# Hybrid transformer layer: windowed attention plus state-space scan, projections, layer norm

A Trainium2 kernel in Tile, and a series of changes to it. Each change is traced through the code, then its result is given.

The input projection runs as a list of jobs, each multiplying a weight block by token blocks with a seven-product block scheme whose operands are split into a high and a low F32R part. Token operands live in one-slot `home` tiles of pool `tp`, while weight operands rotate through the three `w` slots of `wp`, except operand 4 of a narrow job, which has `w4`; Vector, Scalar and GpSimd prepare them, and `after` and `flush` place that work between the matmul groups. Later jobs interleave the convolution and the state-space scan, and a second part runs attention over eight head pairs and then the output projection with `residual`, `add` and `norm`. In that second part finished attention tiles hand their slots, listed in `ring`, to output weights fetched by `load_w`. The compute engines keep the order in which the code issues their work, and semaphores derived from tile accesses order engines and DMAs against each other.

## The inputs

The reference program's inputs, by name, type and shape:

~~~text
x: float32 [1, 2048, 1024]
w_in: float32 [1, 1024, 6672]
conv_w: float32 [1, 4, 1536]
conv_b: float32 [1, 1536]
dt_bias: float32 [1, 16]
a_log: float32 [1, 16]
d_skip: float32 [1, 16]
att_norm_g: float32 [1, 1024]
ssm_norm_g: float32 [1, 1024]
w_out: float32 [1, 2048, 1024]
ln_g: float32 [1, 1024]
ln_b: float32 [1, 1024]
~~~

## The kernel

This version passes the check below. Parts that the changes do not touch are left out, as marked.

~~~python
from contextlib import ExitStack
import numpy as np
import concourse.bass as bass
import concourse.tile as tile
from concourse import mybir
from concourse._compat import with_exitstack
F32 = mybir.dt.float32
F32R = mybir.dt.float32r
AF = mybir.ActivationFunctionType
OP = mybir.AluOpType
PSUM = bass.MemoryType.PSUM
DRAM = bass.MemoryType.DRAM
S = 2048
D = 1024
NR = 16
NJ = 128
BIG = 1.0e30
EPS = 1e-5
RR = [4 * (r % 4) + r // 4 for r in range(NR)]
OPTS = dict(schedule_with_timeline_sim=True)
ALPHA = float(np.float32(2.0 ** 0.25))
@with_exitstack
def hybrid_layer(ctx, tc, xb, xc, w52, wv, wdt, convw, convb, dtb, alog, dskp, gcol, wout,
                 lng, lnb, tabs, cst, out):
    nc = tc.nc
    def dap(t, off, ap):
        return bass.AP(tensor=t.tensor, offset=t.offset + off, ap=ap)
    ORDER = [*range(8, 16), *range(8)]
    consts = ctx.enter_context(tc.tile_pool(name="consts", bufs=1))
    dram = ctx.enter_context(tc.tile_pool(name="scr", bufs=1, space=DRAM))
    def dtile(name, shape):
        return dram.tile(shape, F32, name=name, tag=name)
# ... lines 33 to 49 left out
    ident = consts.tile([128, 128], F32, name="ident")
    one = consts.tile([128, 1], F32, name="one")
    nc.gpsimd.memset(one, 1.0)
    epst = consts.tile([128, 1], F32, name="epst")
    nc.gpsimd.memset(epst, EPS)
    gc = consts.tile([128, 16], F32, name="gc")
    LEFT = ("B11", "T1", "B21", "T2", "B22", "T4", "T3")
    with ExitStack() as c1:
        pp = c1.enter_context(tc.tile_pool(name="pp", bufs=5, space=PSUM))
        ss = c1.enter_context(tc.tile_pool(name="ss", bufs=3, space=PSUM))
        tp = c1.enter_context(tc.tile_pool(name="tp", bufs=1, reuse_waits="tile"))
        T = {}
        def home(nm, x, dt=F32R):
            return tp.tile([128, 4, 512], dt, name=f"T{nm}{x}")
        wp = c1.enter_context(tc.tile_pool(name="wp", bufs=1, reuse_waits="tile"))
        ev = c1.enter_context(tc.tile_pool(name="ev", bufs=6, reuse_waits="tile"))
        late = c1.enter_context(tc.tile_pool(name="late", bufs=1))
        sd, H = None, None
        later, count = {}, [0]
        def after(n, f):
            later.setdefault(count[0] + n, []).append(f)
        def flush():
            while later.get(count[0]):
                later[count[0]].pop(0)()
            count[0] += 1
        class Tokens:
            def __init__(self, p, place=("T2", "h")):
                self.p, self.r = p, {}
                self.place = {"R11": ("T1", "l"), "R22": place, "R21": ("T4", "h"), "R12": ("T3", "l")}
# ... lines 79 to 83 left out
            def tiles(self):
                self.r["X"] = [wp.tile([128, 512], F32, name="wr", bufs=7) for _ in range(4)]
            BLOCK = {"R11": 0, "R12": 1, "R21": 2, "R22": 3}
            def load(self, nm, queue, ks=(0, 1, 2, 3), n=4):
                src = xb[self.p, self.BLOCK[nm]]
                few = nm == "R12" and not self.wide
                if few:
                    n = 1
                    if ks[0] == 0:
                        self.tiles()
                elif ks[0] == 0:
                    self.r[nm] = home(*self.place[nm], F32)
                for k in ks[::n]:
                    t = self.r["X"][k] if few else self.r[nm][:, k:k + n].rearrange("p k t -> p (k t)")
                    queue.dma_start(t, src[:, 512 * k:512 * (k + n)])
            def at(self, nm, s):
                return self.r["X"][s.start] if nm == "X" else self.r[nm][:, s]
# ... lines 101 to 118 left out
            def cut(ks, names):
                n = 1 if "X" in names else 2
                return [slice(k, k + min(n, len(ks))) for k in ks[::n]]
            STEPS = {"B11": ("split", "B11", "R11"), "T1r": ("minus", "T1", "X", "R11", ("B22", "l")),
# ... lines 123 to 125 left out
                     "T4": ("split", "T4", "T4"), "T3": ("split", "T3", "X")}
            def step(self, n, ks=(0, 1, 2, 3)):
                f, *a = self.steps[n]
                place = a.pop() if isinstance(a[-1], tuple) else None
                if place:
                    getattr(self, f)(*a, ks, place)
                else:
                    getattr(self, f)(*a, ks)
        def column_load(q, ct0, ct1, queue, part=False):
            def load(nm, ct, h):
                q[nm] = wp.tile([128, 4, 128], F32, name="wr", bufs=7)
                queue.dma_start(q[nm], w52[ct][:, 4 * h:4 * h + 4, :])
            def first():
                if not part:
                    q["S1"] = wp.tile([128, 4, 128], F32, name="wr", bufs=7)
                load("A11", ct0, 0)
            steps = [first, lambda: load("A12", ct0, 1), lambda: load("A22", ct1, 1)]
            return steps if part else steps + [lambda: load("A21", ct1, 0)]
        def wide_load(q, s, pool):
            def load(nm, queue, ks=(0, 1, 2, 3)):
                ci, kh = int(nm[1]) - 1, int(nm[2]) - 1
                if ks[0] == 0:
                    q[nm] = pool.tile([128, 4, 256], F32, name=nm) if nm != "A12" else wp.tile([128, 4, 256], F32, name="w4")
                a, b = ks[0], ks[-1] + 1
                queue.dma_start(q[nm][:, a:b].rearrange("p k c -> p (k c)"), wv[s, ci, kh][:, 256 * a:256 * b])
            q["S1"] = pool.tile([128, 4, 256], F32, name="S1")
            return load
        class Slots:
            def __init__(self, wide):
                self.wide, self.t, self.two = wide, {}, {}
            def __getitem__(self, i):
                if i not in self.t:
                    if self.wide:
                        self.t[i] = wp.tile([128, 2, 4, 256], F32R, name="w", bufs=3)
                    elif i == 4:
                        self.t[i] = wp.tile([128, 2, 4, 128], F32R, name="w4")
                    else:
                        j, x = (i // 2, i % 2) if i < 4 else (2, i - 5)
                        if j not in self.two:
                            self.two[j] = wp.tile([128, 2, 2, 4, 128], F32R, name="w", bufs=3)
                        self.t[i] = self.two[j][:, x]
                return self.t[i]
        SUMS = (1, 3, 4, 6)
        def column_side(W, q, save, low=nc.gpsimd):
            tt = lambda o, a, b, op=OP.subtract: nc.vector.tensor_tensor(q[o], q[a], q[b], op=op)
            def two(i, nm, ks=(0, 1, 2, 3)):
                s = slice(ks[0], ks[-1] + 1)
                h, l, r = W[i][:, 0, s], W[i][:, 1, s], q[nm][:, s]
                nc.scalar.copy(h, r)
                low.tensor_tensor(l, r, h.bitcast(F32), op=OP.subtract)
                if ks[-1] == 3:
                    save(i, W[i])
            def sums():
                tt("S1", "A21", "A22", OP.add)
                tt("A21", "A11", "A21")
            def third():
                tt("A12", "A12", "A11")
                two(3, "A11")
            return two, [lambda: two(0, "A11"), sums, lambda: two(1, "S1"), lambda: two(2, "A12"),
                         lambda: tt("A11", "S1", "A11"), third,
                         lambda: two(4, "A12"), lambda: two(5, "A22"), lambda: two(6, "A21")]
        def column_reload(W, u, q):
            def step(i):
                t = W[i]
                if i in SUMS:
                    nc.gpsimd.dma_start(t.rearrange("p a k c -> p (a k c)"), d_wc[u, i])
                else:
                    nm = {0: "A11", 2: "A12", 5: "A22"}[i]
                    nc.scalar.copy(t[:, 0], q[nm])
                    nc.gpsimd.tensor_tensor(t[:, 1], q[nm], t[:, 0].bitcast(F32), op=OP.subtract)
            return [lambda i=i: step(i) for i in range(7)]
        def wide_reload(W, s):
            def step(i):
                nc.gpsimd.dma_start(W[i].rearrange("p a k c -> p (a k c)"), d_wv[s, i])
            return [lambda i=i: step(i) for i in range(7)]
        def keep(ps):
            e = ev.tile([128, 512], F32, name="ev")
            nc.scalar.copy(e, ps)
            return e
        def products(W, fin, to=None):
            def mm(ps, i, start=True):
                w, (th, tl) = W[i], T[LEFT[i]]
                for k in range(4):
# ... lines 209 to 212 left out
                    nc.tensor.matmul(ps, w[:, 1, k], th[:, k], start=False, stop=(k == 3),
                                     skip_group_check=not start)
            def put(ci, q, a, e, op=OP.add):
                if to:
                    v = lambda x: x.rearrange("p (s j) -> p s j", j=NJ)
# ... lines 218 to 221 left out
            pa, pd, pc, pb = [pp.tile([128, 512], F32, name="pp") for _ in range(4)]
# ... lines 223 to 244 left out
        def wide_products(W, fin, ramp=False, more=lambda nm: None):
            def mm(ps, i, start=True):
# ... lines 247 to 256 left out
                return ps
            def put(ci, q, a, e, op=OP.add):
                for b in range(2):
                    nc.vector.tensor_tensor(e[b], a[b], e[b], op=op)
                    after(1, lambda b=b: fin(ci, q, b, e[b]))
            both = lambda ps: [keep(x) for x in ps]
            t = [pp.tile([128, 512], F32, name="pp") for _ in range(4)]
            pa, pc = t[0::2], t[1::2]
            def first():
                p5.extend(both(mm(pc, 1)))
                more("T1")
                flush()
            def second():
                put(0, 0, mm([ss.tile([128, 512], F32, name="ss") for _ in range(2)], 2), p1)
                more("B21")
                flush()
# ... lines 273 to 285 left out
            pd = [ss.tile([128, 512], F32, name="ss") for _ in range(2)]
# ... lines 287 to 293 left out
        def fin_v(s, p):
            def f(ci, q, b, e):
                for x in range(2):
                    nc.sync.dma_start(dap(d_v[0], 4 * (8 * p + 4 * q + 2 * b + x) * D + 512 * s + 256 * ci,
                                          [[64 * D, 32], [D, 4], [1, 256]]), e[:, 256 * x:256 * x + 256])
            return f
        def steps_of(p, pool, wd):
            banks = {0: pp.tile([128, 512], F32, name="pp")}
            e = pool.tile([128, 512], F32, name="de")
            def sums(nm):
                c, a, x = {"B11": (0, 0, 0), "T1": (1, 0, None), "B21": (0, 1, 1), "B22": (1, 1, 2)}[nm]
                if c not in banks:
                    banks[c] = ss.tile([128, 512], F32, name="ss")
                ps = banks[c]
                for k in range(4):
                    for j, w in ((0, 32), (1, 16)):
                        nc.tensor.matmul(ps[0:w, :], wd[:, k + 4 * a, 0:w], T[nm][j][:, k],
                                         start=(a == k == j == 0), stop=(k == 3 and j == 1), skip_group_check=True)
                if x is not None:
                    nc.scalar.copy(e[32 * x:32 * x + 32], ps[0:32])
            def turn():
                ps = ss.tile([128, 512], F32, name="ss")
                for r in range(4):
                    nc.tensor.transpose(ps[:, 96 * r:96 * r + 96], e[0:96, r * NJ:r * NJ + NJ], ident[0:96, 0:96])
                y = pool.tile([128, 3, 4, 32], F32, name="dt4")
                nc.scalar.copy(y, ps[:, 0:384].rearrange("p (r x c) -> p x r c", x=3, r=4))
                add = lambda o, a, b: nc.vector.tensor_tensor(o, a, b, op=OP.add)
                z = y[:, :, :, 0:16]
                add(z, z, y[:, :, :, 16:32])
                add(z[:, 2], z[:, 2], z[:, 0])
                nc.sync.dma_start(d_dt[:, 8 * p:8 * p + 8].rearrange("p (x r) c -> p x r c", x=2), z[:, 1:3])
            return sums, turn
        def split_w(e, hf, raw, t):
            g = gc[:, e:e + 1]
            nc.scalar.activation(t[:, 0], raw, AF.Copy, scale=g)
            nc.vector.scalar_tensor_tensor(t[:, 1], raw, g, t[:, 0].bitcast(F32), op0=OP.mult, op1=OP.subtract)
            after(2, lambda: nc.gpsimd.dma_start(d_wo[e][:, :, hf * 512:hf * 512 + 512], t.bitcast(F32)))
        def wout_load(pool, j):
            e, hf = j // 2, j % 2
            raw = pool.tile([128, 512], F32, name="woraw", bufs=3)
            nc.scalar.dma_start(raw, wout[e * 128:e * 128 + 128, hf * 512:hf * 512 + 512])
            after(3, lambda: split_w(e, hf, raw, pool.tile([128, 2, 512], F32R, name="wot", bufs=4)))
        def fin_z(p, i):
            def f(ci, q, e):
                nc.scalar.activation(e, e, AF.Silu)
                s = 512 * (2 * p + q)
                nc.sync.dma_start(d_za[i + ci][:, s:s + 512], e)
            return f
        def fin_qk(p, i, to):
            def f(ci, q, e):
                s = 512 * (2 * p + q)
                nc.sync.dma_start(to[i + ci][:, s:s + 512], e)
            return f
        def fin_zs(p, i):
            t = cp.tile([128, 16, 2, 8, 8], F32, name="ez", bufs=1)
            def f(ci, q, e):
                nc.scalar.activation(t[:, :, ci, 4 * q:4 * q + 4].rearrange("p n r j -> p r n j"),
                                     e.rearrange("p (r n j) -> p r n j", r=4, j=8), AF.Silu)
                if (ci, q) == (1, 0):
                    nc.sync.dma_start(dap(d_zs[i // 4], 256 * p + i % 4 * 64,
                                          [[512, 128], [128 * 512, 16], [1, 128]]),
                                      t.rearrange("p n c r j -> p n (c r j)"))
            return f
        def fin_u(i):
            def f(ci, q, e):
                nc.sync.dma_start(d_cu[i + ci][:, q], e)
            return f
        def conv_tile(i, U):
            u = cp.tile([128, 19, NJ], F32, name="U", bufs=2)
# ... lines 363 to 367 left out
        def conv_fin(i, U):
            def f(ci, q, e):
                nc.vector.tensor_copy(U[ci][:, 1 + q, 1:NJ], U[ci][:, 17 + q, 0:NJ - 1])
                if (ci, q) in ((1, 0), (0, 1)):
                    for n, g in conv_steps(U[ci], i + ci):
                        after(n + (3 if i == 10 else 5) * ci, g)
            return f
        def conv_steps(U, i):
            acc, out = {}, []
            def first(c):
                acc[c] = ss.tile([128, 512], F32, name="ss")
                nc.scalar.activation(acc[c], U[:, 4 * c:4 * c + 4, :].rearrange("p s j -> p (s j)"), AF.Copy,
                                     scale=cw[:, i, 0:1])
            def tap(c, j):
                nc.vector.scalar_tensor_tensor(acc[c], U[:, 4 * c + j:4 * c + j + 4, :].rearrange("p s j -> p (s j)"),
                                               cw[:, i, j:j + 1], acc[c], op0=OP.mult, op1=OP.add)
            def last(c):
                if c == 0:
                    out.append(cp.tile([128, 16, NR, 8], F32, name="co", bufs=1))
# ... lines 387 to 407 left out
        def decays(dp):
            nonlocal cs
            ones = dp.tile([128, 128], F32, name="ones")
            nc.gpsimd.memset(ones, 1.0)
            dtbt = dp.tile([128, 16], F32, name="dtbt")
            nc.sync.dma_start(dtbt, dtb)
            al = dp.tile([128, 16], F32, name="al")
# ... lines 415 to 417 left out
            xr = dp.tile([128, 16, 16], F32, name="xr")
# ... lines 419 to 422 left out
            u = dp.tile([128, 16, 16], F32, name="u")
            nc.scalar.activation(u, xr, AF.Abs)
            nc.scalar.activation(u, u, AF.Exp, scale=-1.0)
            z = dp.tile([128, 16, 16], F32, name="z")
# ... lines 427 to 430 left out
            z2 = dp.tile([128, 16, 16], F32, name="z2")
            nc.vector.tensor_tensor(z2, z, z, op=OP.mult)
            h = dp.tile([128, 16, 16], F32, name="h")
# ... lines 434 to 445 left out
            adt = dp.tile([128, 16, 16], F32, name="adt")
            nc.vector.tensor_tensor(adt, dts, bb(al), op=OP.mult)
            yield
            pc = ss.tile([128, 512], F32, name="ss")
# ... lines 450 to 452 left out
            cs = late.tile([128, 16, 16], F32, name="wdr")
# ... lines 454 to 458 left out
            pt2 = ss.tile([128, 512], F32, name="ss")
# ... lines 460 to 462 left out
            cst2 = dp.tile([128, 2, 128], F32, name="cst2")
            nc.vector.tensor_copy(cst2, pt2[:, 0:256].rearrange("p (i l) -> p i l", l=128))
            nc.sync.dma_start(dap(d_cs, 0, [[128, 128], [128 * 128, 2], [1, 128]]), cst2)
        def copy_v(s, b):
            o = (b % 4 * 512 + b // 4 * 16) * D + 512 * s
            nc.gpsimd.dma_start(dap(d_v[1], b * 128 * D + 512 * s, [[16 * D, 8], [D, 16], [1, 512]]),
                                dap(d_v[0], o, [[64 * D, 8], [D, 16], [1, 512]]))
# ... lines 470 to 472 left out
        def ssd_load(n, g):
            A = dict(n=n, g=g)
            A["xs"] = xs = sd.tile([128, 4, 128], F32, name="xs", bufs=3)
            nc.scalar.dma_start(xs, d_xs[g][n])
            A["bc"] = bc = sd.tile([128, 2, 128], F32, name="bc", bufs=3)
            nc.scalar.dma_start(bc, d_bc[g][:, n])
            return A
        def ssd_decay(A):
            n, g = A["n"], A["g"]
            A["csb"] = csb = sd.tile([128, 8, 128], F32, name="csb", bufs=1)
            nc.scalar.dma_start(csb, dap(d_cs, (n * 16 + g * 8) * 128, [[0, 128], [128, 8], [1, 128]]))
        def ssd1(A):
            n, g, xs, bc, csb = [A[k] for k in ("n", "g", "xs", "bc", "csb")]
            px = ss.tile([128, 512], F32, name="ss")
            for c in range(4):
                nc.tensor.transpose(px[:, c * 128:(c + 1) * 128], xs[:, c, :], ident)
            A["xdt"] = xdt = sd.tile([128, 512], F32, name="xdt")
            nc.vector.tensor_tensor(h64(xdt), h64(px), b64(dts, n, g), op=OP.mult)
            A["pb"] = pb = ss.tile([128, 512], F32, name="ss")
            nc.tensor.transpose(pb[:, 0:128], bc[:, 0, :], ident)
            nc.tensor.matmul(pb[:, 128:256], bc[:, 0, :], bc[:, 1, :], start=True, stop=True)
            if n < 15:
                A["bs"] = bs = [sd.tile([128, 128], F32R, name=f"bs{p}", bufs=b) for p, b in (("h", 2), ("l", 1))]
                nc.scalar.copy(bs[0], pb[:, 0:128])
                A["xde"] = xde = sd.tile([128, 512], F32, name="xde")
                nc.gpsimd.tensor_tensor(h64(xde), h64(xdt), b64(een, n, g), op=OP.mult)
            A["mt"] = mt = sd.tile([128, 8, 128], F32, name="mt")
# ... lines 500 to 502 left out
        def ssd2(A):
# ... lines 504 to 509 left out
            if n < 15:
                A["xds"] = xds = [sd.tile([128, 512], F32R, name=f"xde{p}") for p in "hl"]
                nc.scalar.copy(xds[0], A["xde"])
                nc.gpsimd.tensor_tensor(xds[1], A["xde"], xds[0].bitcast(F32), op=OP.subtract)
            if n:
                A["e2"] = e2 = sd.tile([128, 4, 128], F32, name="e2")
# ... lines 516 to 518 left out
        def ssd3(A):
            g = A["g"]
            A["xd"] = xd = sd.tile([128, 4, 128], F32, name="xd")
            A["zt"] = zt = sd.tile([128, 2, 4, 64], F32, name="zt", bufs=1)
            nc.scalar.dma_start(zt, d_zs[g][A["n"]])
        def ssd4(A):
            n, g, xdt, mt, xd = [A[k] for k in ("n", "g", "xdt", "mt", "xd")]
            if n:
                po = ss.tile([128, 512], F32, name="ss")
# ... lines 528 to 534 left out
            pd = ss.tile([128, 512], F32, name="ss")
# ... lines 536 to 542 left out
            if n:
                nc.gpsimd.tensor_tensor(xd, xd, y, op=OP.add)
        def ssd5(A):
            n, g, xd, zt = [A[k] for k in ("n", "g", "xd", "zt")]
            if n < 15:
                bs, xds = A["bs"], A["xds"]
                pst = ss.tile([128, 512], F32, name="ss")
                for i, (a, b) in enumerate(((0, 0), (0, 1), (1, 0))):
                    nc.tensor.matmul(pst, bs[a], xds[b], start=(i == 0), stop=(i == 2))
                if n:
                    nc.vector.tensor_tensor(H[g], H[g], pst, op=OP.add)
                else:
                    nc.vector.tensor_copy(H[g], pst)
# ... lines 556 to 567 left out
        base = {"c": 40, "s": 32, "q": 0, "k": 8, "z": 24}
        layout = [Slots(x[0] == "v") for _, x in jobs]
        units = [(n, g) for n in range(16) for g in range(2)]
        spots = [7 * 26 + 2 + 4 * i if i < 13 else 7 * 36 + 4 * (i - 13) for i in range(32)]
        SSD, U2, Un, Q = {}, None, None, {}
        def ssd_plan():
            nonlocal sd, H
            cps.close()
            sd = c1.enter_context(tc.tile_pool(name="sd", bufs=1, side="right", reuse_waits="tile"))
            H = [sd.tile([128, 512], F32, name=f"H{g}") for g in range(2)]
            def load(i):
                SSD[i] = ssd_load(*units[i])
            for i, at in enumerate(spots):
                n0 = at - count[0]
                after(max(n0 - 6, 0 if i else 1), lambda i=i: load(i))
                after(n0 - 3, lambda i=i: ssd_decay(SSD[i]))
                for d, f in ((0, ssd1), (1, ssd2), (2, ssd3), (3, ssd4), (4, ssd5)):
                    after(n0 + d, lambda i=i, f=f: f(SSD[i]))
        def keep_wide(s):
            return lambda i, t: nc.sync.dma_start(d_wv[s, i], t.rearrange("p a k c -> p (a k c)").bitcast(F32))
        def keep_sums(u):
            def f(i, t):
                if u is not None and i in SUMS:
                    nc.sync.dma_start(d_wc[u, i], t.rearrange("p a k c -> p (a k c)").bitcast(F32))
            return f
        def ask(m, n, queue):
# ... lines 594 to 596 left out
            if kind == "v":
                if n == 1 and ph == 1 and i == 1:
                    f = wide_load(Q.setdefault(m + 1, {}), i, vr)
                    for t, nm in ((0, "A11"), (0, "A21"), (1, "A22"), (1, "A12")):
                        after(t, lambda nm=nm: f(nm, queue))
                return
            if n == 1 and m:
# ... lines 604 to 606 left out
            for t, f in zip(times, column_load(Q.setdefault(m + n, {}), ct, ct + 1, queue, ph == 2)):
                after(t, f)
        def prepare(m):
            ph, (kind, i) = jobs[m + 1]
            wide_now = jobs[m][1][0] == "v"
            W, q = layout[m + 1], Q.setdefault(m + 1, {})
            if kind == "v":
                if ph == 1 and i == 1:
                    two, fs = column_side(W, q, keep_wide(1))
                    times = (4, 4, 5, 6, 6, 7, 8, 9, 10)
                else:
                    fs, times = wide_reload(W, i), (2, 4, 6, 7, 8, 9, 10)
            elif ph == 2:
                fs = column_reload(W, rest.index((kind, i)), q)
                times = (4, 4, 5, 5, 6, 6, 7) if wide_now else (1, 2, 3, 4, 5, 7, 8)
            else:
                u = rest.index((kind, i)) if ph == 1 and (kind, i) in rest else None
                two, fs = column_side(W, q, keep_sums(u), nc.gpsimd if m else nc.vector)
                times = (4, 5, 5, 6, 6, 7, 7, 8, 9) if wide_now else (1, 2 + (m == 1), 3 + (m == 1), 3, 4, 5, 6, 7, 8)
            for t, f in zip(times, fs):
                after(t, f)
        MORE = {0: {n: (n,) for n in ("B11", "T1", "B21", "B22")}, 11: {n: (n,) for n in ("B11", "T1", "B21", "B22")}}
        E = mybir.EngineType
        cps, sub = ExitStack(), ExitStack()
        cp = cps.enter_context(tc.tile_pool(name="cpa", bufs=1, side="right", reuse_waits="tile"))
        with tc.manual_schedule(engines={E.PE, E.DVE, E.Activation, E.Pool}):
            tok = Tokens(0, ("T3", "h"))
            Q[0] = {}
            vr = sub.enter_context(tc.tile_pool(name="vr", bufs=1, side="right", reuse_waits="tile"))
            load = wide_load(Q[0], 0, vr)
            two, _ = column_side(layout[0], Q[0], keep_wide(0), nc.vector)
            diff = lambda o, a, b, op=OP.subtract: nc.vector.tensor_tensor(Q[0][o], Q[0][a], Q[0][b], op=op)
            load("A11", nc.sync, (0, 1))
            tok.load("R11", nc.sync, (0,), 1)
            tok.load("R11", nc.sync, (1,), 1)
            load("A11", nc.sync, (2, 3))
            tok.load("R11", nc.sync, (2, 3), 2)
            wdraw = vr.tile([128, 8, 16], F32, name="wd")
            nc.sync.dma_start(wdraw, wdt)
            two(0, "A11", (0, 1))
            load("A12", nc.scalar)
            tok.load("R21", nc.sync)
            tok.step("B11", (0,))
            load("A21", nc.scalar)
            tok.step("B11", (1,))
            load("A22", nc.scalar)
            wdr = late.tile([128, 8, 32], F32R, name="wdr")
            dt = steps_of(0, vr, wdr)
            tok.load("R12", nc.sync)
            two(0, "A11", (2, 3))
            tok.step("B11", (2,))
            tok.step("B11", (3,))
            nc.scalar.copy(wdr[:, :, 0:16], wdraw)
            nc.vector.tensor_tensor(wdr[:, :, 16:32], wdraw, wdr[:, :, 0:16].bitcast(F32), op=OP.subtract)
            two(2, "A12")
            tok.step("B21")
            nc.sync.dma_start(ident, cst[:, 0:128])
            nc.sync.dma_start(gc, gcol)
            tok.load("R22", nc.sync)
            tri = late.tile([128, 128], F32, name="tri")
            nc.sync.dma_start(tri, cst[:, 128:256])
            cw = late.tile([128, 12, 4], F32, name="cw")
            nc.sync.dma_start(cw, convw)
            cb = late.tile([128, 12], F32, name="cb")
            nc.sync.dma_start(cb, convb)
            dsk = late.tile([128, 8], F32, name="dsk")
            nc.sync.dma_start(dsk, dskp)
            dts = late.tile([128, 16, 16], F32, name="dts")
            cs = None
            een = late.tile([128, 15, 16], F32, name="een")
            dec = late.tile([128, 15, 16], F32, name="dec")
            first = [("S1", "A21", "A22", OP.add), ("T1r", (0, 1)), (1, "S1"), ("T1r", (2, 3)), ("T1",),
                     ("S1", "S1", "A11"), ("T2r", (0, 1)), (3, "S1"), ("T2r", (2, 3))]
            for t, fs in enumerate((first, [("T2",)], [("B22",), ("A12", "A12", "S1"), ("T3r",), (4, "A12")],
                                    [("T4r",), ("T4",), (5, "A22")], [("T3",), ("A21", "A11", "A21"), (6, "A21")])):
                for n, *a in fs:
                    after(t, lambda f=two if isinstance(n, int) else diff if n in Q[0] else tok.step, a=a, n=n: f(n, *a))
            after(6, dt[1])
            for j in range(16):
                later.setdefault(95 + 4 * j, []).append(lambda j=j: copy_v(0, j))
# ... lines 687 to 689 left out
            for m, (ph, (kind, i)) in enumerate(jobs):
                p = ph % 2
                if m + 1 < len(jobs):
                    prepare(m)
                    if jobs[m + 1][0] != ph:
                        tok = Tokens(jobs[m + 1][0] % 2)
                        for t, nm in ((0, "R12"), (1, "R11"), (3, "R22"), (5, "R21")):
                            after(t, lambda nm=nm, k=tok: k.load(nm, nc.gpsimd))
                        for t, n in ((3, "B11"), (4, "T1r"), (5, "T1"), (6, "T2r"), (6, "T3r"), (7, "B21"), (7, "B22"),
                                     (8, "T2"), (9, "T4r"), (9, "T4"), (10, "T3")):
                            after(t, lambda n=n, k=tok: k.step(n))
                ask(m, 1, nc.scalar)
                ask(m, 2, nc.scalar)
                if kind == "v":
                    if m == 11:
                        dt = steps_of(1, vr, wdr)
                        after(5, dt[1])
                        dps = decays(vr)
                        after(6, lambda: next(dps, None))
                    if m == 12:
                        for t in (0, 1, 2, 2, 3, 4, 5, 6):
                            after(t, lambda: next(dps, None))
                    more = lambda nm, m=m, dt=dt: [dt[0](n) for n in MORE.get(m, {}).get(nm, ())]
                    wide_products(layout[m], fin_v(i, p), m == 0, more)
                else:
                    if 13 < m + 1 < len(jobs) and jobs[m + 1][1][0] == "c":
                        Un = [None]
                        after(6, lambda i=jobs[m + 1][1][1], U=Un: (U.clear(), conv_tile(i, U)))
                    to = None
                    if kind == "c" and p == 0:
                        fin = fin_u(i)
                    elif kind == "c":
                        U, U2 = U2 or [], None
                        if not U:
                            after(0, lambda i=i, U=U: conv_tile(i, U))
                        after(5, lambda i=i, U=U: conv_tile(i + 1, U))
                        to = lambda ci, q, U=U: U[ci][:, 5 + q:19:4, :]
                        fin = conv_fin(i, U)
# ... lines 728 to 733 left out
                    if m == 25:
                        after(5, ssd_plan)
                    U2, Un = Un, None
                    products(layout[m], fin, to)
                if m == 0:
                    sub.close()
                    wo = sub.enter_context(tc.tile_pool(name="wo", bufs=1, side="right", reuse_waits="tile"))
                if m == 10:
                    sub.close()
                    cps.close()
                    vr = sub.enter_context(tc.tile_pool(name="vr2", bufs=1, side="right", reuse_waits="tile"))
                if m == 12:
                    sub.close()
                    cp = cps.enter_context(tc.tile_pool(name="cpb", bufs=1, side="right", reuse_waits="tile"))
            while any(later.values()):
                flush()
    with ExitStack() as c2:
        qk = [c2.enter_context(tc.tile_pool(name=f"qk{i}", bufs=1, side="right", reuse_waits="tile")) for i in range(2)]
        stp = c2.enter_context(tc.tile_pool(name="stp", bufs=2, side="right", reuse_waits="tile"))
        cm_ = c2.enter_context(tc.tile_pool(name="cm", bufs=1, side="right", reuse_waits="tile"))
        psN = c2.enter_context(tc.tile_pool(name="psN", bufs=1, space=PSUM, reuse_waits="tile"))
        io = c2.enter_context(tc.tile_pool(name="io", bufs=1, reuse_waits="tile"))
        psS = c2.enter_context(tc.tile_pool(name="psS", bufs=4, space=PSUM, reuse_waits="tile"))
        psT = c2.enter_context(tc.tile_pool(name="psT", bufs=2, space=PSUM, reuse_waits="tile"))
        f2 = lambda a: a.rearrange("p r j -> p (r j)")
        f4 = lambda a: a.rearrange("p a b j -> p (a b j)")
        def load_pair(pr):
            A = {"pr": pr, "num": [], "tab": {}, "v": {}, "vs": {}}
            A["st"] = stp.tile([128, 192], F32, name="st")
            return A
        def load_x(A, x):
            t = qk[A["pr"] % 2].tile([128, NR, NJ], F32, name=x)
            nc.gpsimd.dma_start(f2(t), (d_q if x == "q" else d_k)[A["pr"]])
            A[x] = {0: t} if x == "q" else t
        def load_tab(A, d, queue=nc.sync):
            pr = A["pr"]
            tb = A["tab"][d] = io.tile([128, 2, (128, 320, 320)[d]], F32, name=f"tb{d}", bufs=1)
            c0 = (0, 128, 448)[d]
            queue.dma_start(tb, tabs[2 * pr:2 * pr + 2, :, c0:c0 + tb.shape[2]].rearrange("h p c -> p h c"))
        def load_v(A, x, d):
            o, t, c0 = int(x == "vs"), io.tile([128, 16, 128], F32, name=x, bufs=3), A["pr"] * 128
# ... lines 775 to 781 left out
        def stat(A, k, d, h, blk):
# ... lines 783 to 789 left out
            return A["st"][:, c:c + 1]
        def first(d, qd, b):
            return d == 0 or qd == 0 and (d == 1 or b == 0)
        def permute(A, d):
            src, t = A["q"][0], io.tile([128, 16, 128], F32, name="ex", bufs=3)
# ... lines 795 to 805 left out
        def cols(d, qd, half, i):
            w = 128 if first(d, qd, 2 * i + half) else 192
            return slice(384 - w, 384) if i else slice(0, w)
# ... lines 809 to 817 left out
        def scores(A, d, qd, half):
            P = io.tile([128, 2, 512], F32, name="P", bufs=3)
            tab = A["tab"][d]
            sp = [psS.tile([128, 512], F32, name="S") for h in range(2)]
# ... lines 822 to 843 left out
        def warm(A):
            ps = psT.tile([128, 512], F32, name="T")
            x = A["k"]
            for n in range(2):
                nc.tensor.matmul(ps, x[:, 0, :], x[:, 4:8, :].rearrange("p r j -> p (r j)"), start=True, stop=True)
        def transposes(d, qd, half, P):
            tp = psT.tile([128, 2, 2, 128], F32, name="T")
# ... lines 851 to 853 left out
            pt = io.tile([128, 2, 2, 128], F32, name="PT", bufs=4)
# ... lines 855 to 858 left out
            tc_ = psT.tile([128, 2, 2, 128], F32, name="T")
            for h in range(2):
                nc.tensor.transpose(tc_[:, 0, h], P[:, h, 128:256], ident)
            pc = io.tile([128, 2, 128], F32, name="PC", bufs=2)
# ... lines 863 to 865 left out
        def values(A, d, qd, half, pts):
            pt, pc = pts
            if half == 0:
                if qd == 0:
                    A["num"].append(cm_.tile([128, NR, NJ], F32, name="num", bufs=6))
                A["N"] = [psN.tile([128, 512], F32, name=f"N{i}") for i in range(2)]
# ... lines 872 to 874 left out
            def mm(o, l, r, start):
                nc.tensor.matmul(o, l, r, start=start, stop=True, skip_group_check=True)
# ... lines 877 to 907 left out
        def statistics(A, part):
            pr, st, dst = A["pr"], A["st"], d_st[A["pr"]]
            w = (128, 64)[part]
            ps = psT.tile([128, 512], F32, name="T")
            nc.tensor.transpose(ps[0:w, 0:128], st[:, 128 * part:128 * part + w], ident)
            t = cm_.tile([128, 128], F32, name="sT", bufs=1)
# ... lines 914 to 927 left out
        def gather(A):
            cm = A["cm"] = cm_.tile([128, 3, 2, 32], F32, name="cm")
            (nc.sync if A["pr"] == 7 else nc.gpsimd).dma_start(cm, dap(d_st[A["pr"]], 0, [[32, 128], [2 * S, 6], [1, 32]]))
        def weights(A, part):
            m_, s_ = A["cm"][:, :, 0], A["cm"][:, :, 1]
            if part == 0:
                mm = A["mm"] = cm_.tile([128, 32], F32, name="mm")
                nc.vector.tensor_tensor(mm, m_[:, 0], m_[:, 1], op=OP.min)
                nc.vector.tensor_tensor(mm, mm, m_[:, 2], op=OP.min)
                nc.vector.tensor_tensor(m_, mm[:, None, :].to_broadcast([128, 3, 32]), m_, op=OP.subtract)
                nc.scalar.activation(m_, m_, AF.Exp)
                return
            mm = A["mm"]
            nc.vector.tensor_tensor(s_, s_, m_, op=OP.mult)
            nc.vector.tensor_tensor(mm, s_[:, 0], s_[:, 1], op=OP.add)
            nc.vector.tensor_tensor(mm, mm, s_[:, 2], op=OP.add)
            nc.vector.reciprocal(mm, mm)
            nc.vector.tensor_tensor(m_, m_, mm[:, None, :].to_broadcast([128, 3, 32]), op=OP.mult)
            nc.sync.dma_start(dap(d_wd[A["pr"]], 0, [[32, 128], [2 * S, 3], [1, 32]]), m_)
        def combine(A, k):
# ... lines 948 to 952 left out
            if k in (0, 1, 3):
                d = k - k // 2
                wb = A["wb"] = cm_.tile([128, NR, NJ], F32, name="wb", bufs=3)
# ... lines 956 to 961 left out
            elif k < 5:
                eng.tensor_tensor(A["wb"], A["wb"], A["acc"], op=OP.add)
                A["acc"] = A["wb"]
            elif last:
                for i in range(4):
                    u7.append(io.tile([128, 2, 2, 128], F32, name="PT", bufs=4).rearrange("p a b t -> p (a b) t"))
                    eng.tensor_tensor(u7[i].rearrange("p n (r j) -> p r n j", j=8), pv(A["acc"])[:, :, 4 * i:4 * i + 4],
                                      pv(zt7)[:, :, 4 * i:4 * i + 4], op=OP.mult)
            else:
                zt = cm_.tile([128, NR, NJ], F32, name="wb", bufs=3)
                nc.sync.dma_start(f2(zt), d_za[pr])
                u = f2(cm_.tile([128, NR, NJ], F32, name="wb", bufs=3))
                eng.tensor_tensor(pu(u), pv(A["acc"]), pv(zt), op=OP.mult)
                (nc.gpsimd if pr == 6 else nc.sync).dma_start(dap(d_ua, pr * 128, [[7 * 128, 128], [128 * 7 * 128, 16], [1, 128]]),
                                  u.rearrange("p (n t) -> p n t", t=128))
        ring = {"ex": (io, 3), "v": (io, 3), "vs": (io, 3), "num": (cm_, 6), "wb": (cm_, 3)}
        ring.update({f"{x}_{i}": (qk[i], 1) for x in "qk" for i in range(2)})
        W, SP, u7, free, os_ = {}, {}, [], [], []
        def big(name, dt=F32R):
            pool, n = ring[name]
            return f2(pool.tile([128, NR, NJ], dt, name=name.split("_")[0], bufs=n))
        def load_w(e, hf, name=None):
            if name:
                W[e] = big(name).rearrange("p (a c) -> p a c", a=2)
            s = slice(0, D) if hf is None else slice(hf * 512, hf * 512 + 512)
            nc.gpsimd.dma_start(W[e][:, :, s], d_wo[e][:, :, s])
        def row():
            return f2(io.tile([128, 2, 512], F32, name="P", bufs=3))
        def part(t, a):
            return t[:, a * D:a * D + D].rearrange("p (c t) -> p c t", t=128)
# ... lines 992 to 999 left out
        def split(n, br, cs=slice(0, 8), parts=(0, 1)):
# ... lines 1001 to 1007 left out
            if 1 in parts:
                (nc.gpsimd if (n, br) == (0, 1) else nc.vector).tensor_tensor(
                    part(t, 1)[:, cs], u[:, cs], part(t, 0)[:, cs].bitcast(F32), op=OP.subtract)
        def squares(n, br):
            u = raw.pop((n, br))
            nc.scalar.activation(u, u, AF.Square)
            tbs.append(tbs.pop(0))
            sr[n, br] = f2(io.tile([128, 2, 128], F32, name=tbs[0], bufs=1))[:, 0:128]
            nc.vector.tensor_reduce(sr[n, br], u.rearrange("p c t -> p t c"), axis=mybir.AxisListType.X, op=OP.add)
        def residual(n):
            o = O[n] = os_[n // 2][:, n % 2 * D:n % 2 * D + D] if n < 4 else O.pop(n - 4)
            (nc.gpsimd if n < 2 else nc.scalar if n < 4 else nc.sync).dma_start(o, xc[n * 128:(n + 1) * 128, :])
        def scaled(n):
            nc.scalar.activation(O[n], O[n], AF.Copy, scale=ALPHA)
        raw, sr, tbs = {}, {}, ["tb1", "tb2"]
        banks = [("S", psS), ("S", psS), ("S", psS), ("S", psS), ("T", psT), ("T", psT)]
        pns = ["N0", "N1"]
        def product(n, br, hf):
# ... lines 1026 to 1030 left out
            ps = pool.tile([128, 512], F32, name=name)
# ... lines 1032 to 1040 left out
            pn = psN.tile([128, 512], F32, name=pns[0])
# ... lines 1042 to 1045 left out
            return ps
        def add(n, br, hf, ps):
            r, o = small[:, 8 * n + br:8 * n + br + 1], O[n][:, hf * 512:hf * 512 + 512]
            nc.vector.scalar_tensor_tensor(o, ps, r, o, op0=OP.mult, op1=OP.add)
        def norm(n):
            o = O[n]
# ... lines 1052 to 1060 left out
            if n == 15:
                for s in (slice(0, 512), slice(512, D)):
                    nc.vector.scalar_tensor_tensor(o[:, s], o[:, s], mv[:, 0:1], lg[:, s], op0=OP.subtract,
                                                   op1=OP.mult)
                    nc.vector.scalar_tensor_tensor(o[:, s], o[:, s], sd_, lb[:, s], op0=OP.mult, op1=OP.add)
                    nc.sync.dma_start(rows[:, s], o[:, s])
                return
            nc.vector.tensor_scalar(o, o, mv[:, 0:1], sd_, op0=OP.subtract, op1=OP.mult)
            nc.gpsimd.tensor_tensor(o, o, lg, op=OP.mult)
            nc.gpsimd.tensor_tensor(o, o, lb, op=OP.add)
            nc.sync.dma_start(rows, o)
        O = {}
        pairs = {}
        STEPS = {(0, 0, 0): (None, "v", 0, 2), (0, 0, 1): (None, "vs", 0, 2), (1, 0, 0): (0, "q", 1),
                 (1, 1, 0): (1, "k", 1), (1, 2, 0): (2, "v", 1, 0), (1, 3, 0): (3, None, 0), (2, 0, 0): (None, "v", 1, 1),
                 (2, 1, 0): (4, "vs", 1, 1), (2, 2, 0): (5, None, 0)}
        LOADS = {(0, 0, 0): ((8, None, "k_0"),), (1, 0, 1): ((9, None, "q_0"),), (1, 1, 0): ((10, None, "ex"),),
                 (1, 2, 0): ((11, None, "vs"),), (1, 2, 1): ((12, 0, "q_1"),), (1, 3, 0): ((13, 0, "v"),),
                 (2, 0, 0): ((14, 0, "v"), (15, 0, "vs")), (2, 1, 0): ((12, 1, None), (13, 1, None)),
                 (2, 1, 1): ((14, 1, None), (15, 1, None))}
        todo = [(pr, d, qd, half) for pr in range(8) for d in range(3) for qd in range(4) for half in range(2)]
        pts = {}
        TA = 2
        E = mybir.EngineType
        with tc.manual_schedule(engines={E.PE, E.DVE, E.Activation, E.Pool}):
            for i in range(len(todo) + TA + 1):
                if i < len(todo):
                    pr, d, qd, half = todo[i]
                    if i == 0:
# ... lines 1090 to 1093 left out
                        for k in range(3):
# ... lines 1095 to 1097 left out
                            if k:
                                load_v(pairs[0], "vs", k)
                        permute(pairs[0], 1)
                    if (d, qd, half) == (0, 0, 0):
# ... lines 1102 to 1108 left out
                if i > TA:
# ... lines 1110 to 1140 left out
                    if pr == 7 and at in ((1, 0, 0), (1, 0, 1)):
                        load_v(pairs[7], ("v", "vs")[half], 2)
                    if at == (2, 2, 0) and pr < 7:
                        permute(pairs[pr + 1], 1)
                    if pr < 7:
                        continue
                    for e, hf, name in LOADS.get(at, ()):
                        load_w(e, hf, name)
                    if at == (2, 3, 0):
# ... lines 1150 to 1152 left out
                    if at == (2, 0, 0):
                        zt7 = cm_.tile([128, NR, NJ], F32, name="num", bufs=6)
                        nc.gpsimd.dma_start(f2(zt7), d_za[7])
                        X = big("ex", F32)
# ... lines 1157 to 1159 left out
            A = pairs[7]
            small = stp.tile([128, 192], F32, name="st")
            os_.append(X)
            free.append(big("ex"))
            fetch_raw(2, 1)
            squares(0, 1)
# ... lines 1166 to 1234 left out
    def fill(lo, qpos, kpos, dil):
        steps = qpos - kpos
        ok = (steps >= 0) & (steps <= 128)
        for h in range(16):
            t[h, :, lo:lo + steps.shape[1]] = np.where(ok, np.float32(-8.0) * slopes[h] * (steps * dil).astype(np.float32),
                                                       np.float32(-8.0 * BIG))
# ... lines 1241 to 1250 left out
def _consts():
    c = np.zeros((128, 256), np.float32)
    p = np.arange(128)
    tl = 16 * (p % 8) + np.array(RR)[p // 8]
    c[:, 0:128] = np.eye(128)
    c[:, 128:256] = tl[:, None] <= tl[None, :]
    return c
def _arrays(x, w_in, conv_w, conv_b, dt_bias, a_log, d_skip, att_norm_g, ssm_norm_g, w_out, ln_g, ln_b):
    A = {}
# ... lines 1260 to 1279 left out
def kernel(**inputs):
# ... lines 1281 to 1284 left out
    args = [nc.dram_tensor(n, a.shape, mybir.dt.from_np(a.dtype), kind="ExternalInput").ap()
            for n, a in arrays.items()]
    args.append(nc.dram_tensor("out_0_dram", (S, D), F32, kind="ExternalOutput").ap())
# ... lines 1288 to 1293 left out
~~~

## The check

Each version is built for the chip and then run in the instruction-level simulator with its race detector on. The run must end, and the outputs must be finite and agree with the reference within bounds. A version can fail by a data race (a PSUM bank conflict among them), a semaphore race, a deadlock, NaN or inf, wrong values, a read of memory that it has not written, or a refusal by the build. The simulator fills memory that was never written with NaN and refuses most reads of bytes that still belong to an earlier tile. Tile gives a tile its slot at its first write; tiles of one tag take their slots in the order in which the code first writes them, while other ready work may be reordered; a deadlock over slots is found when the kernel is built.

## Change 1, to the kernel above

~~~diff
--- before.py
+++ after.py
@@ -634,15 +634,12 @@
             Q[0] = {}
             vr = sub.enter_context(tc.tile_pool(name="vr", bufs=1, side="right", reuse_waits="tile"))
             load = wide_load(Q[0], 0, vr)
-            two, _ = column_side(layout[0], Q[0], keep_wide(0), nc.vector)
-            diff = lambda o, a, b, op=OP.subtract: nc.vector.tensor_tensor(Q[0][o], Q[0][a], Q[0][b], op=op)
+            two, wsteps = column_side(layout[0], Q[0], keep_wide(0), nc.vector)
             load("A11", nc.sync, (0, 1))
             tok.load("R11", nc.sync, (0,), 1)
             tok.load("R11", nc.sync, (1,), 1)
             load("A11", nc.sync, (2, 3))
             tok.load("R11", nc.sync, (2, 3), 2)
-            wdraw = vr.tile([128, 8, 16], F32, name="wd")
-            nc.sync.dma_start(wdraw, wdt)
             two(0, "A11", (0, 1))
             load("A12", nc.scalar)
             tok.load("R21", nc.sync)
@@ -650,19 +647,20 @@
             load("A21", nc.scalar)
             tok.step("B11", (1,))
             load("A22", nc.scalar)
+            wdraw = vr.tile([128, 8, 16], F32, name="wd")
+            nc.sync.dma_start(wdraw, wdt)
             wdr = late.tile([128, 8, 32], F32R, name="wdr")
             dt = steps_of(0, vr, wdr)
             tok.load("R12", nc.sync)
+            tok.load("R22", nc.sync)
             two(0, "A11", (2, 3))
-            tok.step("B11", (2,))
-            tok.step("B11", (3,))
+            tok.step("B11", (2, 3))
+            two(2, "A12")
+            tok.step("B21")
             nc.scalar.copy(wdr[:, :, 0:16], wdraw)
             nc.vector.tensor_tensor(wdr[:, :, 16:32], wdraw, wdr[:, :, 0:16].bitcast(F32), op=OP.subtract)
-            two(2, "A12")
-            tok.step("B21")
             nc.sync.dma_start(ident, cst[:, 0:128])
             nc.sync.dma_start(gc, gcol)
-            tok.load("R22", nc.sync)
             tri = late.tile([128, 128], F32, name="tri")
             nc.sync.dma_start(tri, cst[:, 128:256])
             cw = late.tile([128, 12, 4], F32, name="cw")
@@ -675,12 +673,13 @@
             cs = None
             een = late.tile([128, 15, 16], F32, name="een")
             dec = late.tile([128, 15, 16], F32, name="dec")
-            first = [("S1", "A21", "A22", OP.add), ("T1r", (0, 1)), (1, "S1"), ("T1r", (2, 3)), ("T1",),
-                     ("S1", "S1", "A11"), ("T2r", (0, 1)), (3, "S1"), ("T2r", (2, 3))]
-            for t, fs in enumerate((first, [("T2",)], [("B22",), ("A12", "A12", "S1"), ("T3r",), (4, "A12")],
-                                    [("T4r",), ("T4",), (5, "A22")], [("T3",), ("A21", "A11", "A21"), (6, "A21")])):
-                for n, *a in fs:
-                    after(t, lambda f=two if isinstance(n, int) else diff if n in Q[0] else tok.step, a=a, n=n: f(n, *a))
+            wsteps[1]()
+            wsteps[2]()
+            tok.step("T1r")
+            tok.step("T1")
+            for t, fs in enumerate(((4, 5, "T2r"), ("T2",), ("B22", 6, "T3r"), ("T4r", "T4", 7), ("T3", 8))):
+                for f in fs:
+                    after(t, wsteps[f] if isinstance(f, int) else lambda f=f: tok.step(f))
             after(6, dt[1])
             for j in range(16):
                 later.setdefault(95 + 4 * j, []).append(lambda j=j: copy_v(0, j))
~~~

In the first job's set-up, the change takes the weight sums from `wsteps` instead of `diff`, runs `T1r` and `T1` before the job loop, and moves the `R22` and `wdraw` loads. Two things are to be checked: whether `A11`, `A12`, `A21` and `S1` hold the right values at each in-place `wsteps` step, and whether `R11` and the raw `T1` stay readable in their `home` slots until their last readers.

`column_side` puts two operations in `sums`: `tt("S1", "A21", "A22", OP.add)`, then `tt("A21", "A11", "A21")`. It runs as `wsteps[1]()`, after both `two(0, "A11", ...)` calls and `two(2, "A12")`, so `W[0]` and `W[2]` take unmodified data and `A21` becomes the original `A11` minus `A21`. `wsteps[2]()` splits `S1` into `W[1]`. At time 0, step 4 sets `A11` to `S1 - A11`; step 5 subtracts that from `A12` and splits `A11` into `W[3]`. Steps 6, 7 and 8 read this `A12`, the untouched `A22` and the `A21` of `sums`. `W[0]`, `W[2]` and `W[1]` fill the three `w` slots, so the set-up needs no matmul to free one.

`R11` sits in `("T1", "l")`. Its readers `B11` and `T1r` are issued before `tok.step("T1")`, and a later tile of that one-slot tag waits for them; no matmul is among them. The raw `T1` sits in `("B22", "l")`. `T1` follows in the set-up and `T2r` at time 0, while `B22` comes at time 2. These steps stand in the same order as in the version it starts from, so both contents last as long as they are needed.

Verdict: it passes the check.

Result: the version passed the check.

## Change 2, on top of change 1

~~~diff
--- before.py
+++ after.py
@@ -1015,7 +1015,7 @@
             nc.vector.tensor_reduce(sr[n, br], u.rearrange("p c t -> p t c"), axis=mybir.AxisListType.X, op=OP.add)
         def residual(n):
             o = O[n] = os_[n // 2][:, n % 2 * D:n % 2 * D + D] if n < 4 else O.pop(n - 4)
-            (nc.gpsimd if n < 2 else nc.scalar if n < 4 else nc.sync).dma_start(o, xc[n * 128:(n + 1) * 128, :])
+            (nc.scalar if 1 < n < 4 else nc.sync).dma_start(o, xc[n * 128:(n + 1) * 128, :])
         def scaled(n):
             nc.scalar.activation(O[n], O[n], AF.Copy, scale=ALPHA)
         raw, sr, tbs = {}, {}, ["tb1", "tb2"]
@@ -1073,10 +1073,9 @@
         STEPS = {(0, 0, 0): (None, "v", 0, 2), (0, 0, 1): (None, "vs", 0, 2), (1, 0, 0): (0, "q", 1),
                  (1, 1, 0): (1, "k", 1), (1, 2, 0): (2, "v", 1, 0), (1, 3, 0): (3, None, 0), (2, 0, 0): (None, "v", 1, 1),
                  (2, 1, 0): (4, "vs", 1, 1), (2, 2, 0): (5, None, 0)}
-        LOADS = {(0, 0, 0): ((8, None, "k_0"),), (1, 0, 1): ((9, None, "q_0"),), (1, 1, 0): ((10, None, "ex"),),
-                 (1, 2, 0): ((11, None, "vs"),), (1, 2, 1): ((12, 0, "q_1"),), (1, 3, 0): ((13, 0, "v"),),
-                 (2, 0, 0): ((14, 0, "v"), (15, 0, "vs")), (2, 1, 0): ((12, 1, None), (13, 1, None)),
-                 (2, 1, 1): ((14, 1, None), (15, 1, None))}
+        LOADS = {(1, 0, 0): ((8, None, "k_0"),), (1, 1, 0): ((9, None, "q_0"),), (1, 2, 0): ((10, None, "ex"),),
+                 (1, 3, 0): ((11, None, "vs"),), (2, 0, 0): ((12, 0, "q_1"), (13, 0, "v")), (2, 1, 0): ((14, 0, "v"),),
+                 (2, 1, 1): ((15, 0, "vs"),)}
         todo = [(pr, d, qd, half) for pr in range(8) for d in range(3) for qd in range(4) for half in range(2)]
         pts = {}
         TA = 2
~~~

The change rewrites the `LOADS` table, with fewer entries at later positions, and issues the DMAs of `residual(0)` and `residual(1)` from `nc.sync`. Two things are to be checked: whether both column halves of `W[12]` to `W[15]` are written before `product` reads them, and whether every `ring` slot that `load_w` takes is released without needing work queued behind that load.

`load_w` copies all 1024 columns when `hf` is `None`, and otherwise only the 512 starting at `hf * 512`. `LOADS` now has `(12, 0, "q_1")`, `(13, 0, "v")`, `(14, 0, "v")` and `(15, 0, "vs")`; the entries `(12, 1, None)` to `(15, 1, None)`, which fetched the right halves in the version it starts from, are gone. `W[12]` is 2048 elements per partition viewed as 2 by 1024, so its one DMA writes elements 0-511 and 1024-1535 and leaves 512-1023 and 1536-2047.

`W[12]` takes the single `q` slot of `qk[1]`, last held by pair 7's `q` from `load_x`, since 7 % 2 = 1. `add` puts a 512-column product at `hf * 512`, so the product with `hf` 1 reads the right half of `W[12]`. Those bytes still belong to pair 7's `q`, and the read is refused; a chip would multiply by stale queries.

The slots themselves are no obstacle. All eight loads move to later positions, `q_1` from `(1, 2, 1)` to `(2, 0, 0)`, behind the old tiles' readers. The fault is the missing halves, the same in `W[13]` to `W[15]`.

Verdict: it reads memory that it has not written, or goes out of bounds.

Result: the version read memory that it had not written, or went out of bounds.

~~~text
RuntimeError: Attempt to read data for sbuf tensor q_19449 (id: 1901) accessed memory that's potentially conflicting with
  - q_17959 (line 764, id: 1784)
~~~

## Change 3, to the kernel above

~~~diff
--- before.py
+++ after.py
@@ -653,16 +653,15 @@
             wdr = late.tile([128, 8, 32], F32R, name="wdr")
             dt = steps_of(0, vr, wdr)
             tok.load("R12", nc.sync)
+            tok.load("R22", nc.sync)
             two(0, "A11", (2, 3))
-            tok.step("B11", (2,))
-            tok.step("B11", (3,))
+            tok.step("B11", (2, 3))
+            two(2, "A12")
+            tok.step("B21")
             nc.scalar.copy(wdr[:, :, 0:16], wdraw)
             nc.vector.tensor_tensor(wdr[:, :, 16:32], wdraw, wdr[:, :, 0:16].bitcast(F32), op=OP.subtract)
-            two(2, "A12")
-            tok.step("B21")
             nc.sync.dma_start(ident, cst[:, 0:128])
             nc.sync.dma_start(gc, gcol)
-            tok.load("R22", nc.sync)
             tri = late.tile([128, 128], F32, name="tri")
             nc.sync.dma_start(tri, cst[:, 128:256])
             cw = late.tile([128, 12, 4], F32, name="cw")
~~~

The change issues the `R22` load earlier, joins the last two `B11` steps into one, and puts `two(2, "A12")` and the `B21` step ahead of the two writes of `wdr`. Two things are to be checked: whether the `("T3", "h")` slot is free for `R22` and kept until its last reader, and whether `wdr` is complete before the `sums` matmuls read it.

`place` gives `R11` the home `("T1", "l")`, `R21` `("T4", "h")`, `R12` `("T3", "l")` and, for `Tokens(0, ("T3", "h"))`, `R22` `("T3", "h")`; each tag of `tp` has one slot. Ahead of the moved load, the only code that touches `tp` is the other three token loads and the `B11` steps on blocks 0 and 1, whose row is `("split", "B11", "R11")`. No tile of tag `TT3h` exists yet, so the DMA gets an empty slot. The slot is released only after every accessor of `R22`. `T2r` at time 0 and `B22` and `T3r` at time 2 are all issued ahead of `T3` at time 4, so no later claim displaces it early. For the joined step, `cut` turns `(2, 3)` into the one `slice(2, 4)`.

`wdr` has 32 columns: `nc.scalar.copy` writes 0:16 and the Vector subtraction 16:32, after reading 0:16. Both still stand in the set-up, with `wdraw` requested earlier. `sums` reads `wd[:, k + 4 * a, 0:w]` only through `more`, inside `wide_products` in the job loop. Its matmuls depend on both writers, so they see all 32 columns.

Verdict: it passes the check.

Result: the version passed the check.
